# Hybrid layer of windowed attention, gated recurrence, cross-attention, projection and layer norm

A Trainium2 kernel in Tile, and a series of changes to it. Each change is traced through the code, then its result is given.

The kernel projects 256 tokens and 256 memory rows through weight blocks, runs cross-attention, a gated matrix recurrence and windowed attention, gates their outputs, projects them and normalises the result. Weights and activations arrive by DMA into `raws`, and `split` turns each into a high part (ScalarE) and a low part (VectorE), which TensorE multiplies into `acc` PSUM tiles. `fetch` keeps three weights in `ready`, and `pump` runs queued `stages`, mostly the small attention and gate steps, between groups of large matmuls. Long-lived tiles share the 34 slots of tag `u` in `unit`, and a slot passes on when every accessor of its tile has finished. `in_order` finally chains each engine's instructions in the order in which the code traced them.

## The inputs

The reference program's inputs, by name, type and shape:

~~~text
x: float32 [1, 256, 4096]
mem: float32 [1, 256, 4096]
w_in: float32 [4096, 11272]
conv_w: float32 [4, 1024]
conv_b: float32 [1024]
b_i: float32 [4]
b_f: float32 [4]
m_norm_g: float32 [1024]
rel_bias: float32 [32, 16]
sinks: float32 [16]
w_mem_kv: float32 [4096, 2048]
w_out: float32 [4096, 4096]
ln_g: float32 [4096]
ln_b: float32 [4096]
~~~

## The kernel

This version passes the check below.

~~~python
import math
from collections import deque
from contextlib import ExitStack
from functools import partial
import concourse.bass as bass
import concourse.tile as tile
from concourse import mybir
from concourse._compat import with_exitstack
F32 = mybir.dt.float32
F32R = mybir.dt.float32r
AF = mybir.ActivationFunctionType
ALU = mybir.AluOpType
AX = mybir.AxisListType
P = 128
D = 4096
T = 256
KT = D // P
NEG = -1.0e30
ALPHA = 2.0 ** 0.25
LN_EPS = 1e-5
HEAD_NORM_EPS = 1e-6
LOOK = 2
HELD = 8
WARM = 2
QS = 128 ** -0.5
XS = 256 ** -0.5
A_Q, A_K, A_V, A_Z = 0, 2048, 2560, 3072
M_Q, M_K, M_V, M_I, M_F, M_O, M_Z = 5120, 5632, 6144, 7168, 7172, 7176, 8200
C_Q, C_Z = 9224, 10248
K_ORDER = list(range(16, 24)) + list(range(24, 32)) + list(range(0, 16))
@with_exitstack
def hybrid_layer(ctx, tc, t, out):
    nc = tc.nc
    PSUM = bass.MemoryType.PSUM
    const = ctx.enter_context(tc.tile_pool(name="const", bufs=1))
    unit = ctx.enter_context(tc.tile_pool(name="unit", bufs=34))
    raws = ctx.enter_context(tc.tile_pool(name="raws", bufs=4))
    his = ctx.enter_context(tc.tile_pool(name="his", bufs=3))
    los = ctx.enter_context(tc.tile_pool(name="los", bufs=3))
    half = ctx.enter_context(tc.tile_pool(name="half", bufs=6))
    quarter = ctx.enter_context(tc.tile_pool(name="quarter", bufs=6))
    small = ctx.enter_context(tc.tile_pool(name="small", bufs=2))
    dram = ctx.enter_context(tc.tile_pool(name="dram", bufs=1, space=bass.MemoryType.DRAM))
    acc = ctx.enter_context(tc.tile_pool(name="acc", bufs=4, space=PSUM))
    att = ctx.enter_context(tc.tile_pool(name="att", bufs=4, space=PSUM))
    def U(name, shape=(P, 4, 256), dt=F32):
        return unit.tile(list(shape), dt, name=name, tag="u")
    def H(name, shape=(P, 2, 256), dt=F32):
        return half.tile(list(shape), dt, name=name, tag="h")
    def Q(name, shape=(P, T), dt=F32):
        return quarter.tile(list(shape), dt, name=name, tag="q")
    def psum(name, shape):
        tl = att.tile([P, 512], F32, name=name, tag="att")
        n = 1
        for s in shape[1:]:
            n *= s
        v = tl[: shape[0], :n]
        if len(shape) == 3:
            v = v.rearrange("p (a b) -> p a b", a=shape[1])
        elif len(shape) == 4:
            v = v.rearrange("p (a b c) -> p a b c", a=shape[1], b=shape[2])
        return v
    wr, wc, wv = t["w_rows"], t["w_cols"], t["w_mv"]
    stream, ready, stages = deque(), deque(), deque()
    clock = [0, 0]
    def split(hi, lo, raw):
        nc.scalar.copy(hi, raw)
        nc.vector.tensor_tensor(lo, raw, hi.bitcast(F32), op=ALU.subtract)
    def raw_tile():
        return raws.tile([P, 1024], F32, name="raw", tag="raw")
    def act_tile(c):
        return U(f"act{c}", (P, 2, 2, 256), F32R)
    def load_act(src, dst, c):
        raw = raw_tile()
        nc.sync.dma_start(raw, src[:, c * 1024:(c + 1) * 1024])
        for u in range(2):
            a = act_tile(u)
            split(a[:, :, 0], a[:, :, 1],
                  raw[:, u * 512:(u + 1) * 512].rearrange("p (a b) -> p a b", a=2))
            dst.append(a)
    def w_tiles(pool):
        if pool == "unit":
            return [U(nm, (P, 1024), F32R) for nm in ("hiu", "lou")]
        return [his.tile([P, 1024], F32R, name="hi", tag="hi"),
                los.tile([P, 1024], F32R, name="lo", tag="lo")]
    def load_w(src, shape, pool=""):
        n = shape[0] * shape[1]
        hi, lo = w_tiles(pool)
        raw = raw_tile()
        nc.sync.dma_start(raw[:, :n], src)
        split(hi[:, :n], lo[:, :n], raw[:, :n])
        return [v[:, :n].rearrange("p (a b) -> p a b", a=shape[0]) for v in (hi, lo)]
    def load_first(act, dst, w):
        ra, rw = raw_tile(), raw_tile()
        hi, lo = w_tiles("")
        a = [act_tile(0), act_tile(1)]
        for k in range(4):
            r = ra[:, k * 256:(k + 1) * 256]
            nc.sync.dma_start(r, act[:, k * 256:(k + 1) * 256])
            split(a[k // 2][:, k % 2, 0], a[k // 2][:, k % 2, 1], r)
            if k < 2:
                s = slice(k * 512, (k + 1) * 512)
                nc.sync.dma_start(rw[:, s], w[:, s])
                split(hi[:, s], lo[:, s], rw[:, s])
        dst.extend(a)
        ready.append([v.rearrange("p (a b) -> p a b", a=2) for v in (hi, lo)])
    def fetch(look=LOOK):
        while stream and len(ready) <= look:
            item = stream.popleft()
            if item[0] == "act":
                load_act(*item[1:])
            elif item[0] == "first":
                load_first(*item[1:])
            else:
                ready.append(load_w(*item[1:]))
        return ready.popleft()
    def later(fn, gap=2):
        stages.append((fn, gap, clock[0]))
    def pump():
        clock[0] += 1
        while stages and clock[0] >= stages[0][1] + max(stages[0][2], clock[1]):
            clock[1] = clock[0]
            stages.popleft()[0]()
    def flush():
        while stages:
            stages.popleft()[0]()
    def act_of(act, k):
        a = act[k // 2]
        return a[:, k % 2, 0], a[:, k % 2, 1]
    def mm3(o, xhl, w, kk, tok, cols, first, last):
        xh, xl = xhl
        wh, wl = w[0][:, kk, cols], w[1][:, kk, cols]
        nc.tensor.matmul(o, xh[:, tok], wh, start=first, stop=False)
        nc.tensor.matmul(o, xh[:, tok], wl, start=False, stop=False)
        nc.tensor.matmul(o, xl[:, tok], wh, start=False, stop=last)
    tiles = [slice(0, P), slice(P, T)]
    def rows_tiles():
        return [acc.tile([P, 512], F32, name=f"rows{i}", tag="acc") for i in range(2)]
    def rows_block(get, ncol):
        ps = rows_tiles()
        for g in range(16):
            w = fetch()
            for kk in range(2):
                n = 2 * g + kk
                for i in range(2):
                    mm3(ps[i][:, :ncol], get(n), w, kk, tiles[i], slice(0, ncol), n == 0, n == KT - 1)
            pump()
        return ps
    def cols_block(act, out):
        ps = acc.tile([P, 2, T], F32, name="cols", tag="acc")
        for g in range(4):
            wh, wl = fetch()
            for kk in range(8):
                k = 8 * g + kk
                a = act[k // 2][:, k % 2]
                nc.tensor.matmul(ps, wh[:, kk], a, start=(k == 0), stop=False)
                nc.tensor.matmul(ps[:, 0], wl[:, kk], a[:, 0], start=False, stop=(k == KT - 1))
            pump()
        low = Q("low")
        nc.scalar.copy(low, ps[:, 1])
        nc.vector.tensor_tensor(out, ps[:, 0], low, op=ALU.add)
        return out
    mem, x = [], []
    mem_k, x_k = partial(act_of, mem), partial(act_of, x)
    def plan_rows(b, n=1):
        stream.extend(("w", wr[bb, g], (2, 512)) for bb in range(b, b + n) for g in range(16))
    def plan_cols(b, n):
        stream.extend(("w", wc[bb, g], (8, P)) for bb in range(b, b + n) for g in range(4))
    stream.append(("first", t["memT"], mem, wr[0, 0]))
    for g in range(1, 16):
        if g % 2 == 0:
            stream.append(("act", t["memT"], mem, g // 2))
        stream.append(("w", wr[0, g], (2, 512)))
    plan_rows(1)
    for j in range(8):
        for g in range(4):
            stream.append(("w", wc[j, g], (8, P)))
            if j < 5 and g == 0:
                stream.append(("act", t["xT"], x, j))
            if j == 7 and g > 0:
                stream.append(("act", t["xT"], x, 4 + g))
    plan_cols(8, 8)
    stream.extend(("w", wv[b, g], (2, 344)) for b in range(3) for g in range(16))
    plan_cols(16, 8)
    plan_rows(2, 4)
    plan_cols(24, 4)
    plan_rows(6)
    plan_cols(28, 40)
    plan_rows(7, 7)
    stream.extend(("w", wr[14, g], (2, 512), "unit" if g >= 11 else "") for g in range(16))
    idle = H("idle", (P, 512))
    nc.vector.memset(idle, 0.0)
    ips = psum("idle_ps", (P, 512))
    for _ in range(WARM):
        nc.tensor.matmul(ips, idle[:, :P], idle, start=True, stop=True)
    memv = [[U(f"memv{i}{v}", (P, 1024), F32R) for v in "hl"] for i in range(2)]
    for b in range(2):
        ps = rows_block(mem_k, 512)
        for i in range(2):
            split(*[v[:, b * 512:(b + 1) * 512] for v in memv[i]], ps[i])
    def cload(name, shape, src):
        c = const.tile(list(shape), F32, name=name)
        nc.gpsimd.dma_start(c, src)
        return c
    ident = cload("ident", (P, P), t["ident"])
    causal = cload("causal", (P, P), t["causal"])
    sel = cload("sel", (4, 4, P), t["sel"])
    sink = cload("sink", (P, 16), t["sinks"].partition_broadcast(P))
    convw = cload("convw", (P, 8, 4), t["conv_w"])
    convb = cload("convb", (P, 8), t["conv_b"])
    bi, bf = cload("bi", (4, 1), t["b_i"]), cload("bf", (4, 1), t["b_f"])
    buck = cload("buck", (33, 384), t["buckets"])
    rb = const.tile([33, 16], F32, name="rb")
    nc.gpsimd.dma_start(rb[:32], t["rel_bias"])
    nc.gpsimd.dma_start(rb[32:33], t["neg"])
    ones4 = const.tile([4, P], F32, name="ones4")
    nc.vector.memset(ones4, 1.0)
    bias_d = const.tile([16, 384], F32, name="bias_d")
    bias_dram = [dram.tile([4, P, 384], F32, name=f"bias_dram{g}") for g in range(4)]
    def bias_stage():
        ps = psum("bias_ps", (16, 384))
        nc.tensor.matmul(ps, rb, buck, start=True, stop=True)
        nc.scalar.copy(bias_d, ps)
    def bias_spread(g):
        nc.gpsimd.dma_start(bias_dram[g], bias_d[4 * g:4 * g + 4].unsqueeze(1).to_broadcast([4, P, 384]))
    later(bias_stage)
    for g in range(4):
        later(partial(bias_spread, g), 8)
    def load_bias(g):
        b = U(f"bias{g}")
        src = bass.AP(bias_dram[g].tensor, bias_dram[g].offset + 127,
                      [[383, P], [P * 384, 4], [1, 256]])
        nc.gpsimd.dma_start(b, src)
        return b
    def pair(name, n=4, w=T):
        return [U(f"{name}{v}", (P, n, w), F32R) for v in "hl"]
    def product3(o, lhs, rhs, first=True, last=True):
        nc.tensor.matmul(o, lhs[0], rhs[0], start=first, stop=False)
        nc.tensor.matmul(o, lhs[0], rhs[1], start=False, stop=False)
        nc.tensor.matmul(o, lhs[1], rhs[0], start=False, stop=last)
    memk = [pair(f"memk{i}") for i in range(2)]
    def cols_split(act, dst, j):
        z = cols_block(act, Q("z"))
        split(dst[0][:, j], dst[1][:, j], z)
    for j in range(8):
        cols_split(mem, memk[j // 4], j % 4)
    cq = [pair(f"cq{i}") for i in range(2)]
    co = [U(f"co{i}") for i in range(2)]
    def cross_head(h):
        p, pT = H("c_p"), [H(f"c_pT{v}", dt=F32R) for v in "hl"]
        def scores():
            sc = psum("c_sc", (P, 2, 256))
            for i in range(2):
                for d in range(2):
                    j = 2 * h + d
                    product3(sc[:, i], [v[:, j % 4, i * P:(i + 1) * P] for v in cq[j // 4]],
                             [v[:, j % 4] for v in memk[j // 4]], d == 0, d == 1)
            nm = small.tile([P, 2], F32, name="c_nm")
            nc.vector.tensor_reduce(nm, sc, axis=AX.X, op=ALU.max, negate=True)
            nc.vector.tensor_scalar_mul(nm, nm, XS)
            ssum = small.tile([P, 2], F32, name="c_sum")
            for i in range(2):
                nc.scalar.activation(p[:, i], sc[:, i], AF.Exp, bias=nm[:, i:i + 1], scale=XS,
                                     accum_out=ssum[:, i:i + 1])
            rs = small.tile([P, 2], F32, name="c_rs")
            nc.vector.reciprocal(rs, ssum)
            for i in range(2):
                nc.vector.tensor_scalar_mul(p[:, i], p[:, i], rs[:, i:i + 1])
        def turn():
            tp = psum("c_tp", (P, 2, 2, P))
            for m in range(2):
                for i in range(2):
                    nc.tensor.transpose(tp[:, m, i], p[:, i, m * P:(m + 1) * P], ident)
            split(*[v.rearrange("p a b -> p (a b)") for v in pT], tp.rearrange("p a b c -> p (a b c)"))
        def values():
            o = psum("c_o", (P, 2, 256))
            for d in range(2):
                s = slice(h * 256 + d * P, h * 256 + (d + 1) * P)
                for m in range(2):
                    product3(o[:, d], [v[:, s] for v in memv[m]], [v[:, m] for v in pT], m == 0, m == 1)
            nc.vector.tensor_copy(co[h // 2][:, (h % 2) * 2:(h % 2) * 2 + 2], o)
        later(scores)
        later(turn)
        later(values)
    for j in range(8):
        cols_split(x, cq[j // 4], j % 4)
        if j % 2:
            cross_head(j // 2)
    vext = [U(f"vext{i}", (P, 4, 257)) for i in range(2)]
    gate = [small.tile([P, 8], F32, name=f"gate{i}", bufs=1) for i in range(2)]
    for i in range(2):
        nc.gpsimd.memset(vext[i][:, :, 256:257], 1.0)
    for b in range(3):
        ps = rows_block(x_k, 344)
        lo, hi = b * 344, (b + 1) * 344
        for i in range(2):
            for h in range(4):
                s, e = max(lo, h * 256), min(hi, (h + 1) * 256)
                if s < e:
                    nc.scalar.copy(vext[i][:, h, s - h * 256:e - h * 256], ps[i][:, s - lo:e - lo])
            if b == 2:
                nc.vector.tensor_copy(gate[i], ps[i][:, 336:344])
    g4_units = []
    def g4(name, n=T):
        if n == 1:
            return small.tile([4, 1], F32, name=name, bufs=1)
        k = len(g4_units)
        g4_units.append(U(f"g4_{k // 4}", (4, 4, T)) if k % 4 == 0 else g4_units[k - k % 4])
        return g4_units[k][:, k % 4, :n]
    ig, fg, cc, rr = g4("ig"), g4("fg"), g4("cc"), g4("rr")
    bc, cm, en, mt = g4("bc"), g4("cm"), g4("en"), g4("mt")
    af, ef, uf, lnu = g4("af"), g4("ef"), g4("uf"), g4("lnu")
    ru, logf, inter = g4("ru"), g4("logf"), g4("inter")
    ga, wst, win = small.tile([4, P], F32, name="ga", bufs=1), g4("wst", P), \
        small.tile([4, P], F32, name="win", bufs=1)
    mloc, mnew, nmnew = g4("mloc", 1), g4("mnew", 1), g4("nmnew", 1)
    gcol = small.tile([P, 5, 4], F32, name="gcol", bufs=1)
    dec = U("dec", (P, 4, 2, P))
    def gates_turn():
        gps = psum("g_ps", (4, 2, T))
        for i in range(2):
            for k in range(2):
                nc.tensor.matmul(gps[:, k, i * P:(i + 1) * P], gate[i][:, 4 * k:4 * k + 4], ident,
                                 start=True, stop=True)
        nc.vector.tensor_scalar_add(ig, gps[:, 0], bi)
        nc.vector.tensor_scalar_add(fg, gps[:, 1], bf)
        nc.vector.scalar_tensor_tensor(af, fg, -1.0, fg, op0=ALU.mult, op1=ALU.max)
        nc.scalar.activation(ef, af, AF.Exp, scale=-1.0)
    def gates_u():
        nc.vector.tensor_scalar_add(uf, ef, 1.0)
        nc.scalar.activation(lnu, uf, AF.Ln)
        nc.vector.reciprocal(ru, uf)
        nc.vector.scalar_tensor_tensor(af, uf, 1.0, ef, op0=ALU.subtract, op1=ALU.subtract)
        nc.vector.tensor_tensor(af, af, ru, op=ALU.mult)
    def gates_log():
        nc.vector.tensor_tensor(lnu, lnu, af, op=ALU.subtract)
        nc.vector.scalar_tensor_tensor(logf, fg, 0.0, lnu, op0=ALU.min, op1=ALU.subtract)
        for c in range(2):
            s = slice(c * P, (c + 1) * P)
            nc.vector.tensor_tensor_scan(bc[:, s], ones4, logf[:, s], 0.0, op0=ALU.mult, op1=ALU.add)
        nc.vector.tensor_tensor(cc, ig, bc, op=ALU.subtract)
    def gates_max():
        for c in range(2):
            s = slice(c * P, (c + 1) * P)
            nc.vector.tensor_tensor_scan(cm[:, s], ones4, cc[:, s], -3.0e38, op0=ALU.mult, op1=ALU.max)
        nc.vector.tensor_scalar_add(ga, cc[:, :P], bc[:, P - 1:P])
        nc.vector.tensor_reduce(mloc, ga, axis=AX.X, op=ALU.max)
        nc.vector.tensor_tensor(mnew, mloc, bc[:, P - 1:P], op=ALU.max)
        nc.vector.tensor_scalar_mul(nmnew, mnew, -1.0)
        nc.scalar.activation(wst, ga, AF.Exp, bias=nmnew)
    def gates_exp():
        nc.vector.tensor_copy(inter[:, :P], bc[:, :P])
        nc.vector.tensor_scalar_add(inter[:, P:], bc[:, P:], mnew)
        nc.vector.tensor_tensor(mt, bc, cm, op=ALU.add)
        nc.vector.tensor_tensor(mt, mt, inter, op=ALU.max)
        nc.vector.tensor_tensor(rr, bc, mt, op=ALU.subtract)
        nc.vector.tensor_tensor(win, inter[:, P:], mt[:, P:], op=ALU.subtract)
        nc.scalar.activation(win, win, AF.Exp)
        nc.scalar.activation(en, mt, AF.Exp, scale=-1.0)
    def gates_cols():
        ps = psum("gcol", (P, 5, 4))
        for n, src in enumerate((cc[:, :P], cc[:, P:], en[:, :P], en[:, P:], wst)):
            nc.tensor.matmul(ps[:, n], src, ident[:4, :4], start=True, stop=True)
        nc.vector.tensor_copy(gcol, ps)
    def decay(hp):
        ps = psum("dec_ps", (P, 2, 256))
        for j in range(2):
            nc.tensor.matmul(ps[:, j], sel[:, 2 * hp + j], rr, start=True, stop=True)
        nc.vector.tensor_tensor(
            dec[:, 2 * hp:2 * hp + 2].rearrange("p a b c -> p (a b) c"),
            ps.rearrange("p a (b c) -> p (a b) c", b=2),
            causal.unsqueeze(1).to_broadcast([P, 4, P]), op=ALU.add)
        for h in (2 * hp, 2 * hp + 1):
            for c in range(2):
                nc.scalar.activation(dec[:, h, c], dec[:, h, c], AF.Exp, bias=gcol[:, c, h:h + 1])
    for fn in (gates_turn, gates_u, gates_log, gates_max, gates_exp, gates_cols):
        later(fn, 1)
    for hp in range(2):
        later(partial(decay, hp), 1)
    mq, mk = U("mq"), U("mk")
    for j in range(8):
        xp = Q("xp", (P, 259))
        nc.gpsimd.memset(xp[:, :3], 0.0)
        cols_block(x, xp[:, 3:])
        y = Q("conv")
        nc.vector.tensor_scalar_mul(y, xp[:, 3:259], convw[:, j, 3:4])
        for i in range(3):
            nc.vector.scalar_tensor_tensor(y, xp[:, i:i + T], convw[:, j, i:i + 1], y,
                                           op0=ALU.mult, op1=ALU.add)
        if j < 4:
            nc.scalar.activation(mq[:, j], y, AF.Silu, bias=convb[:, j:j + 1])
        else:
            nc.scalar.activation(y, y, AF.Silu, bias=convb[:, j:j + 1])
            nc.vector.tensor_scalar_mul(mk[:, j - 4], y, QS)
    kt = H("kt", (P, 4, P))
    state = U("state", (P, 4, 257))
    qw = H("qw", (P, 4, P))
    def keys_turn():
        ps = psum("kt_ps", (P, 4, P))
        for h in range(4):
            nc.tensor.transpose(ps[:, h], mk[:, h, :P], ident)
        nc.scalar.copy(kt, ps)
    def state_of(h):
        wvx = Q("wvx", (P, 257))
        nc.vector.tensor_scalar_mul(wvx, vext[0][:, h], gcol[:, 4, h:h + 1])
        def product():
            ps = psum("st_ps", (P, 257))
            nc.tensor.matmul(ps, kt[:, h], wvx, start=True, stop=True)
            nc.scalar.copy(state[:, h], ps)
        return product
    def states(hp):
        fns = [state_of(2 * hp), state_of(2 * hp + 1)]
        stages.appendleft((lambda: [f() for f in fns], 1, clock[0]))
    def weigh_queries():
        ps = psum("wi_ps", (P, 4, P))
        for h in range(4):
            nc.tensor.matmul(ps[:, h], sel[:, h], win, start=True, stop=True)
        nc.vector.tensor_tensor(qw, ps, mq[:, :, P:], op=ALU.mult)
    def m_scores(hp):
        ps = psum("ms_ps", (P, 2, 2, P))
        for j in range(2):
            for c in range(2):
                s = slice(c * P, (c + 1) * P)
                nc.tensor.matmul(ps[:, j, c], mk[:, 2 * hp + j, s], mq[:, 2 * hp + j, s],
                                 start=True, stop=True)
        dv = dec[:, 2 * hp:2 * hp + 2].rearrange("p a b c -> p (a b c)")
        nc.vector.tensor_tensor(dv, ps.rearrange("p a b c -> p (a b c)"), dv, op=ALU.mult)
    later(keys_turn)
    for hp in range(2):
        later(partial(states, hp), 1)
    later(weigh_queries)
    for hp in range(2):
        later(partial(m_scores, hp), 1)
    mo = [U(f"mo{i}") for i in range(2)]
    for b in range(2):
        ps = rows_block(x_k, 512)
        for i in range(2):
            nc.scalar.activation(mo[i][:, 2 * b:2 * b + 2], ps[i].rearrange("p (a b) -> p a b", a=2),
                                 AF.Sigmoid)
    flush()
    mng = U("mng")
    nc.gpsimd.dma_start(mng.rearrange("p a b -> p (a b)"), t["m_norm_g"].partition_broadcast(P))
    mvs = small.tile([P, 2, 2, 2, 2], F32, name="mvs", bufs=1)
    def m_head(i, h):
        ps = psum("mh_ps", (P, 257))
        nc.tensor.matmul(ps, dec[:, h, i], vext[i][:, h], start=True, stop=(i == 0))
        if i == 1:
            nc.tensor.matmul(ps, qw[:, h], state[:, h], start=False, stop=True)
        den = small.tile([P, 1], F32, name="den")
        nc.vector.tensor_scalar(den, ps[:, 256:257], -1.0, gcol[:, 2 + i, h:h + 1],
                                op0=ALU.mult, op1=ALU.max)
        nc.vector.tensor_tensor(den, ps[:, 256:257], den, op=ALU.max)
        nc.vector.reciprocal(den, den)
        nc.vector.scalar_tensor_tensor(mo[i][:, h], ps[:, :256], den, mo[i][:, h],
                                       op0=ALU.mult, op1=ALU.mult)
        st = small.tile([P, 6], F32, name="st")
        nc.vector.bn_stats(st, mo[i][:, h])
        nc.vector.bn_aggr(mvs[:, h // 2, h % 2, i], st)
    def m_norm(hp):
        rstd = rsqrt(nc, small, mvs[:, hp, :, :, 1], HEAD_NORM_EPS, (P, 2, 2))
        for h in (2 * hp, 2 * hp + 1):
            for i in range(2):
                nc.vector.tensor_scalar(mo[i][:, h], mo[i][:, h], mvs[:, hp, h % 2, i, 0:1],
                                        rstd[:, h % 2, i:i + 1], op0=ALU.subtract, op1=ALU.mult)
    mixh, mixl = [None] * 8, [None] * 8
    def mix_unit(c):
        mixh[c], mixl[c] = U(f"mixh{c}", dt=F32R), U(f"mixl{c}", dt=F32R)
    for hp in range(2):
        for h in (2 * hp, 2 * hp + 1):
            for i in range(2):
                later(partial(m_head, i, h), 2 if hp == 0 else 1)
        later(partial(m_norm, hp), 1)
    def m_mix(b, i, z):
        tp = psum("mt_ps", (P, 4, P))
        zf = z.rearrange("p a b -> p (a b)")
        for q in range(4):
            nc.tensor.transpose(tp[:, q], zf[:, q * P:(q + 1) * P], ident)
        hv = mixh[4 + b][:, :, i * P:(i + 1) * P]
        nc.scalar.copy(hv, tp)
        nc.vector.tensor_tensor(mixl[4 + b][:, :, i * P:(i + 1) * P], tp, hv.bitcast(F32),
                                op=ALU.subtract)
    def m_gate(b, ps, i):
        if i == 0:
            mix_unit(4 + b)
        z = H("mz")
        nc.scalar.activation(z, ps[i].rearrange("p (a b) -> p a b", a=2), AF.Silu)
        nc.vector.tensor_tensor(z, z, mng[:, 2 * b:2 * b + 2], op=ALU.mult)
        nc.vector.tensor_tensor(z, z, mo[i][:, 2 * b:2 * b + 2], op=ALU.mult)
        later(partial(m_mix, b, i, z))
    for b in range(2):
        ps = rows_block(x_k, 512)
        for i in range(2):
            later(partial(m_gate, b, ps, i), 1)
    ak = U("ak")
    for j in range(4):
        cols_block(x, ak[:, j])
    flush()
    av = pair("av", 2, 512)
    ps = rows_block(x_k, 512)
    for i in range(2):
        split(av[0][:, i], av[1][:, i], ps[i])
    ao = [None] * 4
    def swa_group(g, aq, bias):
        t0, t1 = H("t0", (P, 4, P)), U("t1")
        pT = [U(f"a_pT{v}", (P, 2, 512), F32R) for v in "hl"]
        pT0 = [H(f"a_pT0{v}", (P, 512), F32R) for v in "hl"]
        nm, se, ssum = (small.tile([P, 2, 4], F32, name=n) for n in ("a_nm", "a_se", "a_sum"))
        def scores():
            ps = psum("a_s0", (P, 4, P))
            for h in range(4):
                nc.tensor.matmul(ps[:, h], aq[:, h, :P], ak[:, g, :P], start=True, stop=True)
            nc.vector.scalar_tensor_tensor(t0, ps, QS, bias[:, :, P:], op0=ALU.mult, op1=ALU.add)
            for hp in range(2):
                ps = psum("a_s1", (P, 2, 256))
                for j in range(2):
                    nc.tensor.matmul(ps[:, j], aq[:, 2 * hp + j, P:], ak[:, g], start=True, stop=True)
                nc.vector.scalar_tensor_tensor(t1[:, 2 * hp:2 * hp + 2], ps, QS,
                                               bias[:, 2 * hp:2 * hp + 2], op0=ALU.mult, op1=ALU.add)
        def exps():
            nc.vector.tensor_reduce(nm[:, 0], t0, axis=AX.X, op=ALU.max, negate=True)
            nc.vector.tensor_reduce(nm[:, 1], t1, axis=AX.X, op=ALU.max, negate=True)
            sk = sink[:, 4 * g:4 * g + 4].unsqueeze(1).to_broadcast([P, 2, 4])
            nc.vector.scalar_tensor_tensor(nm, sk, -1.0, nm, op0=ALU.mult, op1=ALU.min)
            nc.vector.tensor_tensor(se, nm, sk, op=ALU.add)
            nc.scalar.activation(se, se, AF.Exp)
            for h in range(4):
                nc.scalar.activation(t0[:, h], t0[:, h], AF.Exp, bias=nm[:, 0, h:h + 1],
                                     accum_out=ssum[:, 0, h:h + 1])
        def exps1():
            for h in range(4):
                nc.scalar.activation(t1[:, h], t1[:, h], AF.Exp, bias=nm[:, 1, h:h + 1],
                                     accum_out=ssum[:, 1, h:h + 1])
        def norm():
            nc.vector.tensor_tensor(ssum, ssum, se, op=ALU.add)
            nc.vector.reciprocal(ssum, ssum)
            for n, tt in enumerate((t0, t1)):
                for h in range(4):
                    nc.vector.tensor_scalar_mul(tt[:, h], tt[:, h], ssum[:, n, h:h + 1])
        def turn():
            for src, dst in ((t0, pT0), (t1[:, :, :P], [v[:, 0] for v in pT]),
                             (t1[:, :, P:], [v[:, 1] for v in pT])):
                tp = psum("a_tp", (P, 4, P))
                for h in range(4):
                    nc.tensor.transpose(tp[:, h], src[:, h], ident)
                split(*dst, tp.rearrange("p a b -> p (a b)"))
        def values():
            o = ao[g] = U(f"ao{g}")
            vs = [[v[:, kt_, g * P:(g + 1) * P] for v in av] for kt_ in range(2)]
            ps = psum("a_o", (P, 512))
            product3(ps, vs[0], pT0)
            nc.scalar.copy(o[:, :, :P], ps.rearrange("p (a b) -> p a b", a=4))
            ps = psum("a_o", (P, 512))
            for kt_ in range(2):
                product3(ps, vs[kt_], [v[:, kt_] for v in pT], kt_ == 0, kt_ == 1)
            nc.vector.tensor_copy(o[:, :, P:], ps.rearrange("p (a b) -> p a b", a=4))
        for fn, gap in ((scores, 2), (exps, 1), (exps1, 1), (norm, 1), (turn, 1), (values, 2)):
            later(fn, gap)
    for g in range(4):
        bias = load_bias(g)
        aq = U("aq")
        for j in range(4):
            cols_block(x, aq[:, j])
        swa_group(g, aq, bias)
    def gated(o, c, q):
        y = cols_block(x, Q("y"))
        z = Q("z")
        nc.scalar.activation(z, y, AF.Silu)
        nc.vector.tensor_tensor(z, z, o, op=ALU.mult)
        split(mixh[c][:, q], mixl[c][:, q], z)
    for j in range(8):
        if j % 4 == 0:
            mix_unit(6 + j // 4)
        gated(co[j // 4][:, j % 4], 6 + j // 4, j % 4)
    flush()
    for j in range(16):
        if j % 4 == 0:
            mix_unit(j // 4)
        gated(ao[j // 4][:, j % 4], j // 4, j % 4)
    lng, lnb = [], []
    for c in range(4):
        for lst, nm_ in ((lng, "ln_g"), (lnb, "ln_b")):
            u = U(f"{nm_}{c}", (P, 1024))
            nc.gpsimd.dma_start(u, t[nm_][c * 1024:(c + 1) * 1024].partition_broadcast(P))
            lst.append(u)
    def mix_k(n):
        k = K_ORDER[n]
        return mixh[k // 4][:, k % 4], mixl[k // 4][:, k % 4]
    gbs = [H(f"gb{b}", (97, 512), F32R) for b in range(6)]
    gbq = [[Q(f"gb{b}{q}", (97, 256), F32R) for q in range(2)] for b in (6, 7)]
    def gain_rows(b):
        for q in range(2):
            s = slice((b % 2) * 512 + q * 256, (b % 2) * 512 + (q + 1) * 256)
            d = gbs[b][:, q * 256:(q + 1) * 256] if b < 6 else gbq[b - 6][q]
            g, v = lng[b // 2][:, s], lnb[b // 2][:, s]
            nc.scalar.copy(d[:64], g[:64])
            nc.vector.tensor_tensor(d[32:64], g[32:64], d[32:64].bitcast(F32), op=ALU.subtract)
            nc.scalar.copy(d[64:97], v[64:97])
            nc.vector.tensor_tensor(d[96:97], v[96:97], d[96:97].bitcast(F32), op=ALU.subtract)
    cols97 = []
    for i in range(2):
        col = small.tile([P, 97], F32, name=f"col{i}", bufs=1)
        nc.gpsimd.memset(col, 0.0)
        nc.gpsimd.memset(col[:, 64:65], 1.0)
        nc.gpsimd.memset(col[:, 96:97], 1.0)
        cols97.append(col)
    res = []
    stats = [small.tile([P, 8 + i, 6], F32, name=f"stats{i}", bufs=1) for i in range(2)]
    def residual(b, ps, i):
        r = res[b][:, i]
        nc.vector.scalar_tensor_tensor(r, r, ALPHA, ps[i], op0=ALU.mult, op1=ALU.add)
        nc.vector.bn_stats(stats[i][:, b], r)
    def gain(b, i=slice(0, 2)):
        r = res[b][:, i]
        g = lng[b // 2][:, (b % 2) * 512:(b % 2) * 512 + 512]
        if i == slice(0, 2):
            g = g.unsqueeze(1).to_broadcast([P, 2, 512])
        nc.vector.tensor_tensor(r, r, g, op=ALU.mult)
    def load_res(b):
        r = U(f"r{b}", (P, 2, 512))
        nc.sync.dma_start(r.rearrange("p a b -> p (a b)"), t["x_res"][b])
        res.append(r)
    def moments(i):
        mv = small.tile([P, 2], F32, name="mvo")
        nc.vector.bn_aggr(mv, stats[i].rearrange("p a b -> p (a b)"))
        rstd = rsqrt(nc, small, mv[:, 1:2], LN_EPS)
        nb = small.tile([P, 1], F32, name="nb")
        nc.vector.scalar_tensor_tensor(nb, mv[:, 0:1], -1.0, rstd, op0=ALU.mult, op1=ALU.mult)
        nbh = small.tile([P, 1], F32R, name="nbh")
        nc.vector.tensor_copy(nbh, nb)
        col = cols97[i]
        nbf = nbh.bitcast(F32)
        nc.vector.tensor_copy(col[:, 0:33:32], nbf.to_broadcast([P, 2]))
        nc.vector.tensor_scalar(col[:, 1:34:32], nb.to_broadcast([P, 2]), nbf, None, op0=ALU.subtract)
        return rstd, col
    def row_of(col):
        ps = psum("row_ps", (97, P))
        nc.tensor.transpose(ps, col, ident)
        row = small.tile([97, P], F32R, name="row")
        nc.vector.tensor_copy(row, ps)
        return row
    def normed(b, i, rstd, row):
        ps = psum("ln_ps", (P, 512))
        if b < 6:
            nc.tensor.matmul(ps, row, gbs[b], start=True, stop=True)
        else:
            for q in range(2):
                nc.tensor.matmul(ps[:, q * 256:(q + 1) * 256], row, gbq[b - 6][q], start=True, stop=True)
        r = res[b][:, i]
        nc.vector.scalar_tensor_tensor(r, r, rstd, ps, op0=ALU.mult, op1=ALU.add)
        store(b, i)
    def store(b, i):
        nc.sync.dma_start(out[i * P:(i + 1) * P, b * 512:(b + 1) * 512], res[b][:, i])
    for b in range(7):
        load_res(b)
        if b:
            later(partial(gain_rows, b - 1), 4)
        if b == 6:
            later(partial(gain_rows, 6), 4)
            later(partial(gain_rows, 7), 4)
        ps = rows_block(mix_k, 512)
        for i in range(2):
            residual(b, ps, i)
        gain(b)
    load_res(7)
    ps0 = acc.tile([P, 512], F32, name="last0", tag="acc")
    ps1 = [acc.tile([P, 256], F32, name=f"last1{q}", tag="acc") for q in range(2)]
    halves = [slice(0, 256), slice(256, 512)]
    held = []
    for g in range(16):
        w = fetch()
        for kk in range(2):
            n = 2 * g + kk
            mm3(ps0, mix_k(n), w, kk, tiles[0], slice(0, 512), n == 0, n == KT - 1)
            if g < 16 - HELD:
                for q in range(2):
                    mm3(ps1[q], mix_k(n), w, kk, tiles[1], halves[q], n == 0, False)
        if g >= 16 - HELD:
            held.append((g, w))
    residual(7, [ps0], 0)
    gain(7, 0)
    rstd, col = moments(0)
    done = 0
    for q in range(2):
        for g, w in held:
            for kk in range(2):
                n = 2 * g + kk
                mm3(ps1[q], mix_k(n), w, kk, tiles[1], halves[q], False, n == KT - 1)
            if q:
                if done == 0:
                    row = row_of(col)
                while done < 8 and done < 3 + g - held[0][0]:
                    normed(done, 0, rstd, row)
                    done += 1
    if True:
        r = res[7][:, 1]
        for q in range(2):
            s = halves[q]
            nc.vector.scalar_tensor_tensor(r[:, s], r[:, s], ALPHA, ps1[q], op0=ALU.mult, op1=ALU.add)
            nc.vector.bn_stats(stats[1][:, 7 + q], r[:, s])
        rstd, col = moments(1)
        row = row_of(col)
        gain(7, 1)
    for b in range(8):
        normed(b, 1, rstd, row)
    in_order(tc)
def in_order(tc):
    last = {}
    edge = mybir.DependencyInfo(mybir.DependencyClass.NoSync, mybir.DependencyReason.DATA)
    for i in list(tc.nc.cur_bb.bb.instructions):
        if i.engine in last:
            tc.add_manual_dep(i, last[i.engine], edge, reason="order")
        last[i.engine] = i.name
def rsqrt(nc, pool, var, eps, shape=(P, 1)):
    v, y, w = (pool.tile(list(shape), F32, name=n) for n in ("rs_v", "rs_y", "rs_w"))
    nc.vector.tensor_scalar_add(v, var, eps)
    nc.scalar.activation(y, v, AF.Sqrt)
    nc.vector.reciprocal(y, y)
    if shape == (P, 1):
        nc.vector.scalar_tensor_tensor(w, y, y, v, op0=ALU.mult, op1=ALU.mult)
    else:
        nc.vector.tensor_tensor(w, y, y, op=ALU.mult)
        nc.vector.tensor_tensor(w, w, v, op=ALU.mult)
    nc.vector.tensor_scalar(w, w, -0.5, 1.5, op0=ALU.mult, op1=ALU.add)
    nc.vector.tensor_tensor(y, y, w, op=ALU.mult)
    return y
def _buckets():
    import numpy as np
    one = np.zeros((33, 384), np.float32)
    for u in range(384):
        dist = 255 - u
        if not 0 <= dist < 128:
            one[32, u] = 1.0
            continue
        if dist < 16:
            b = dist
        else:
            b = 16 + int(np.float32(math.log(dist / 16.0)) / np.float32(math.log(8.0)) * np.float32(16))
        one[min(b, 31), u] = 1.0
    return one
def _layout(a):
    import numpy as np
    a = {k: np.asarray(v) for k, v in a.items()}
    w_in, w_kv, w_out = a["w_in"], a["w_mem_kv"], a["w_out"]
    def rows(w, width):
        n = w.shape[1] // width
        return w.reshape(16, 2, P, n, width).transpose(3, 0, 2, 1, 4).reshape(n, 16, P, 2 * width)
    def cols(w):
        n = w.shape[1] // P
        return w.reshape(4, 8, P, n, P).transpose(3, 0, 2, 1, 4).reshape(n, 4, P, 1024)
    wo = w_out.reshape(KT, P, D)[K_ORDER].reshape(D, D)
    xm = a["x"][0]
    d = {}
    d["w_rows"] = np.concatenate([
        rows(w_kv[:, 1024:], 512), rows(w_in[:, M_O:M_O + 1024], 512), rows(w_in[:, M_Z:M_Z + 1024], 512),
        rows(w_in[:, A_V:A_V + 512], 512), rows(wo, 512)])
    d["w_cols"] = np.concatenate([
        cols(w_kv[:, :1024]), cols(w_in[:, C_Q:C_Q + 1024]), cols(w_in[:, M_Q:M_Q + 1024]),
        cols(w_in[:, A_K:A_K + 512]), cols(w_in[:, A_Q:A_Q + 2048]), cols(w_in[:, C_Z:C_Z + 1024]),
        cols(w_in[:, A_Z:A_Z + 2048])])
    d["w_mv"] = rows(w_in[:, M_V:M_V + 1032], 344)
    for name, v in (("xT", xm), ("memT", a["mem"][0])):
        d[name] = v.T.reshape(KT, P, T).transpose(1, 0, 2).reshape(P, KT * T)
    d["x_res"] = xm.reshape(2, P, 8, 512).transpose(2, 1, 0, 3).reshape(8, P, 1024)
    d["conv_w"] = a["conv_w"].reshape(4, 8, P).transpose(2, 1, 0)
    d["conv_b"] = a["conv_b"].reshape(8, P).T
    d["b_i"], d["b_f"] = a["b_i"].reshape(4, 1), a["b_f"].reshape(4, 1)
    for name in ("m_norm_g", "rel_bias", "sinks", "ln_g", "ln_b"):
        d[name] = a[name]
    d["ident"] = np.eye(P, dtype=np.float32)
    d["causal"] = np.where(np.arange(P)[:, None] > np.arange(P)[None, :], np.float32(NEG), np.float32(0))
    d["sel"] = np.repeat(np.eye(4, dtype=np.float32)[:, :, None], P, axis=2)
    d["buckets"] = _buckets()
    d["neg"] = np.full((1, 16), NEG, np.float32)
    return {k: np.ascontiguousarray(v) for k, v in d.items()}
def kernel(**inputs):
    import concourse.bacc as bacc
    from concourse.bass_utils import run_bass_kernel_spmd
    nc = bacc.Bacc("TRN2", target_bir_lowering=False, num_devices=1)
    arrays, aps = {}, {}
    for name, a in _layout(inputs).items():
        arrays[f"in_{name}"] = a
        aps[name] = nc.dram_tensor(f"in_{name}", a.shape, mybir.dt.from_np(a.dtype), kind="ExternalInput").ap()
    out = nc.dram_tensor("out_y", (T, D), F32, kind="ExternalOutput").ap()
    with tile.TileContext(nc) as tc:
        hybrid_layer(tc, aps, out)
    r = run_bass_kernel_spmd(nc, [arrays], core_ids=[0])
    return r.results[0]["out_y"].reshape(1, T, D)
~~~

## The check

Each version is built for the chip and then run in the instruction-level simulator with its race detector on. The run must end, and the outputs must be finite and agree with the reference within bounds. A version can fail by a data race (a PSUM bank conflict among them), a semaphore race, a deadlock, NaN or inf, wrong values, a read of memory that it has not written, or a refusal by the build. The simulator fills memory that was never written with NaN and refuses most reads of bytes that still belong to an earlier tile. Tile gives a tile its slot at its first write; tiles of one tag take their slots in the order in which the code first writes them, while other ready work may be reordered; a deadlock over slots is found when the kernel is built.

## Change 1, to the kernel above

~~~diff
--- before.py
+++ after.py
@@ -175,10 +175,8 @@
     for j in range(8):
         for g in range(4):
             stream.append(("w", wc[j, g], (8, P)))
-            if j < 5 and g == 0:
+            if g == (1 if j == 7 else 0):
                 stream.append(("act", t["xT"], x, j))
-            if j == 7 and g > 0:
-                stream.append(("act", t["xT"], x, 4 + g))
     plan_cols(8, 8)
     stream.extend(("w", wv[b, g], (2, 344)) for b in range(3) for g in range(16))
     plan_cols(16, 8)
~~~

This change queues one `xT` chunk in each of the eight `memk` column blocks, where chunks 5 to 7 were all queued in the last block. Two things are to be checked: whether the 34 `unit` slots suffice for `mem`, `memv`, `memk` and `x` until the matmuls reading `mem` release theirs, and whether `x` is complete and in chunk order before the first `cq` block reads it.

`fetch` keeps three weights in `ready`, so a chunk queued behind `wc[j, 0]` is traced by the fetch that serves group 3 of block j-1. Chunk 5 therefore comes in group 3 of block 4. `mem` then holds 16 `unit` slots, `memv` 4, `memk[0]` 2 and `x` 12, which is 34. At the end of block 4 `split` writes `memk[1]` for the first time and needs a 35th. Every `mem` tile is read again through block 7, whose group 0 is the first to release one.

`in_order` chains all later ScalarE instructions behind that `nc.scalar.copy(hi, raw)`. Weights up to `wc[5, 1]` are split already; the copy for `wc[5, 2]` is chained behind the waiting one. TensorE stops at group 2 of block 5, never reaches block 7, and no slot comes free. Meanwhile `wc[5, 2]`, `wc[5, 3]`, `wc[6, 0]` and chunk 6 hold all four `raws` slots, and `wc[6, 1]` waits too.

`dst.append(a)` follows stream order, and chunk 7 is traced before the first `cq` block, so `x` would be ordered and complete. Execution cannot get there.

Verdict: it deadlocks.

Result: the version deadlocked.

~~~text
DeadlockException: Deadlock detected!
Tile memk1h_808 (needed by I-1328, InstTensorCopy from kernel.py::67) is waiting for a slot of tag 'u' of pool 'unit' (bufs=34); all of that tag's slots are held by act0_102, act0_1090, act0_1193, act0_1297, act0_130, act0_174, act0_218, act0_262, act0_306, act0_350, act0_394, act0_750, act0_883, act0_986, act1_103, act1_1093, act1_1196, act1_1300, act1_133, act1_177, act1_221, act1_265, act1_309, act1_353, act1_397, act1_753, act1_886, act1_989, memk0h_806, memk0l_807, memv0h_92, memv0l_93, memv1h_94, memv1l_95.
Tile raw_1408 (needed by I-1409, InstDMACopy from kernel.py::90) is waiting for a slot of tag 'raw' (without tag= or offset=, a tile's tag is its name) of pool 'raws' (bufs=4); all of that tag's slots are held by raw_1334, raw_1356, raw_1378, raw_1398.
[cut]
~~~

## Change 2, to the kernel above

~~~diff
--- before.py
+++ after.py
@@ -63,6 +63,7 @@
     wr, wc, wv = t["w_rows"], t["w_cols"], t["w_mv"]
     stream, ready, stages = deque(), deque(), deque()
     clock = [0, 0]
+    behind = [None]
     def split(hi, lo, raw):
         nc.scalar.copy(hi, raw)
         nc.vector.tensor_tensor(lo, raw, hi.bitcast(F32), op=ALU.subtract)
@@ -120,7 +121,8 @@
         clock[0] += 1
         while stages and clock[0] >= stages[0][1] + max(stages[0][2], clock[1]):
             clock[1] = clock[0]
-            stages.popleft()[0]()
+            with tc.issue_after(behind[0].ins):
+                stages.popleft()[0]()
     def flush():
         while stages:
             stages.popleft()[0]()
@@ -132,7 +134,7 @@
         wh, wl = w[0][:, kk, cols], w[1][:, kk, cols]
         nc.tensor.matmul(o, xh[:, tok], wh, start=first, stop=False)
         nc.tensor.matmul(o, xh[:, tok], wl, start=False, stop=False)
-        nc.tensor.matmul(o, xl[:, tok], wh, start=False, stop=last)
+        behind[0] = nc.tensor.matmul(o, xl[:, tok], wh, start=False, stop=last)
     tiles = [slice(0, P), slice(P, T)]
     def rows_tiles():
         return [acc.tile([P, 512], F32, name=f"rows{i}", tag="acc") for i in range(2)]
@@ -154,7 +156,7 @@
                 k = 8 * g + kk
                 a = act[k // 2][:, k % 2]
                 nc.tensor.matmul(ps, wh[:, kk], a, start=(k == 0), stop=False)
-                nc.tensor.matmul(ps[:, 0], wl[:, kk], a[:, 0], start=False, stop=(k == KT - 1))
+                behind[0] = nc.tensor.matmul(ps[:, 0], wl[:, kk], a[:, 0], start=False, stop=(k == KT - 1))
             pump()
         low = Q("low")
         nc.scalar.copy(low, ps[:, 1])
@@ -691,7 +693,7 @@
                 while done < 8 and done < 3 + g - held[0][0]:
                     normed(done, 0, rstd, row)
                     done += 1
-    if True:
+    with tc.high_priority():
         r = res[7][:, 1]
         for q in range(2):
             s = halves[q]
@@ -702,14 +704,6 @@
         gain(7, 1)
     for b in range(8):
         normed(b, 1, rstd, row)
-    in_order(tc)
-def in_order(tc):
-    last = {}
-    edge = mybir.DependencyInfo(mybir.DependencyClass.NoSync, mybir.DependencyReason.DATA)
-    for i in list(tc.nc.cur_bb.bb.instructions):
-        if i.engine in last:
-            tc.add_manual_dep(i, last[i.engine], edge, reason="order")
-        last[i.engine] = i.name
 def rsqrt(nc, pool, var, eps, shape=(P, 1)):
     v, y, w = (pool.tile(list(shape), F32, name=n) for n in ("rs_v", "rs_y", "rs_w"))
     nc.vector.tensor_scalar_add(v, var, eps)
@@ -781,7 +775,7 @@
         arrays[f"in_{name}"] = a
         aps[name] = nc.dram_tensor(f"in_{name}", a.shape, mybir.dt.from_np(a.dtype), kind="ExternalInput").ap()
     out = nc.dram_tensor("out_y", (T, D), F32, kind="ExternalOutput").ap()
-    with tile.TileContext(nc) as tc:
+    with tile.TileContext(nc, linearize=True) as tc:
         hybrid_layer(tc, aps, out)
     r = run_bass_kernel_spmd(nc, [arrays], core_ids=[0])
     return r.results[0]["out_y"].reshape(1, T, D)
~~~

This change removes `in_order`, builds with `linearize=True`, runs pumped stages under `tc.issue_after(behind[0].ins)`, and puts the final second-half statistics under `tc.high_priority()`. Two things are to be checked: whether the `tc.high_priority()` block and the `linearize=True` order admit one schedule without a cycle, and whether `behind[0]` names an already traced matmul whenever `pump` runs a stage.

The `tc.high_priority()` block stands behind the last `mm3` into `ps1` and uses only results traced before it, so its place in the order closes no cycle. `mm3` and `cols_block` assign `behind[0]` in every group, and `pump()` follows that group's matmuls. At every `pump()` the name therefore holds a traced matmul, and each edge points backward.

What decides is the `unit` pool. After block 4 of `memk`, `mem` holds 16 slots, `memv` 4, `memk` 4 and chunks 0 to 4 of `x` 10, which is all 34. Chunk 5 is queued behind `wc[7, 1]`. Because `fetch` fills `ready` to three weights, the call that serves group 0 of block 7 traces `load_act` for chunk 5 ahead of that group's matmuls. Its first `nc.scalar.copy(hi, raw)` needs a 35th slot.

The first `mem` tile to lose its last reader is `mem[0]`, in exactly that group 0; `memv`, `memk` and `x` have later readers. With `linearize=True` one order binds all engines, so those matmuls stand behind the copy. The copy waits for the slot, the slot for the matmuls, and the matmuls for the copy.

Verdict: it deadlocks.

Result: the version deadlocked.

~~~text
DeadlockException: Deadlock detected!
Tile act0_1517 (needed by I-1518, InstTensorCopy from kernel.py::68) is waiting for a slot of tag 'u' of pool 'unit' (bufs=34); all of that tag's slots are held by act0_102, act0_1090, act0_1193, act0_130, act0_174, act0_218, act0_262, act0_306, act0_350, act0_394, act0_750, act0_883, act0_986, act1_103, act1_1093, act1_1196, act1_133, act1_177, act1_221, act1_265, act1_309, act1_353, act1_397, act1_753, act1_886, act1_989, memk0h_806, memk0l_807, memk1h_808, memk1l_809, memv0h_92, memv0l_93, memv1h_94, memv1l_95.
If the tiles on a line above must be live at the same time, raise bufs= for their tag or give some of them another tag.
  line 778, in kernel: with tile.TileContext(nc, linearize=True) as tc:
~~~

## Change 3, to the kernel above

~~~diff
--- before.py
+++ after.py
@@ -63,6 +63,7 @@
     wr, wc, wv = t["w_rows"], t["w_cols"], t["w_mv"]
     stream, ready, stages = deque(), deque(), deque()
     clock = [0, 0]
+    behind = [None]
     def split(hi, lo, raw):
         nc.scalar.copy(hi, raw)
         nc.vector.tensor_tensor(lo, raw, hi.bitcast(F32), op=ALU.subtract)
@@ -120,7 +121,8 @@
         clock[0] += 1
         while stages and clock[0] >= stages[0][1] + max(stages[0][2], clock[1]):
             clock[1] = clock[0]
-            stages.popleft()[0]()
+            with tc.issue_after(behind[0].ins):
+                stages.popleft()[0]()
     def flush():
         while stages:
             stages.popleft()[0]()
@@ -132,7 +134,7 @@
         wh, wl = w[0][:, kk, cols], w[1][:, kk, cols]
         nc.tensor.matmul(o, xh[:, tok], wh, start=first, stop=False)
         nc.tensor.matmul(o, xh[:, tok], wl, start=False, stop=False)
-        nc.tensor.matmul(o, xl[:, tok], wh, start=False, stop=last)
+        behind[0] = nc.tensor.matmul(o, xl[:, tok], wh, start=False, stop=last)
     tiles = [slice(0, P), slice(P, T)]
     def rows_tiles():
         return [acc.tile([P, 512], F32, name=f"rows{i}", tag="acc") for i in range(2)]
@@ -154,7 +156,7 @@
                 k = 8 * g + kk
                 a = act[k // 2][:, k % 2]
                 nc.tensor.matmul(ps, wh[:, kk], a, start=(k == 0), stop=False)
-                nc.tensor.matmul(ps[:, 0], wl[:, kk], a[:, 0], start=False, stop=(k == KT - 1))
+                behind[0] = nc.tensor.matmul(ps[:, 0], wl[:, kk], a[:, 0], start=False, stop=(k == KT - 1))
             pump()
         low = Q("low")
         nc.scalar.copy(low, ps[:, 1])
@@ -175,10 +177,8 @@
     for j in range(8):
         for g in range(4):
             stream.append(("w", wc[j, g], (8, P)))
-            if j < 5 and g == 0:
+            if g == (1 if j == 7 else 0):
                 stream.append(("act", t["xT"], x, j))
-            if j == 7 and g > 0:
-                stream.append(("act", t["xT"], x, 4 + g))
     plan_cols(8, 8)
     stream.extend(("w", wv[b, g], (2, 344)) for b in range(3) for g in range(16))
     plan_cols(16, 8)
@@ -691,7 +691,7 @@
                 while done < 8 and done < 3 + g - held[0][0]:
                     normed(done, 0, rstd, row)
                     done += 1
-    if True:
+    with tc.high_priority():
         r = res[7][:, 1]
         for q in range(2):
             s = halves[q]
@@ -702,14 +702,6 @@
         gain(7, 1)
     for b in range(8):
         normed(b, 1, rstd, row)
-    in_order(tc)
-def in_order(tc):
-    last = {}
-    edge = mybir.DependencyInfo(mybir.DependencyClass.NoSync, mybir.DependencyReason.DATA)
-    for i in list(tc.nc.cur_bb.bb.instructions):
-        if i.engine in last:
-            tc.add_manual_dep(i, last[i.engine], edge, reason="order")
-        last[i.engine] = i.name
 def rsqrt(nc, pool, var, eps, shape=(P, 1)):
     v, y, w = (pool.tile(list(shape), F32, name=n) for n in ("rs_v", "rs_y", "rs_w"))
     nc.vector.tensor_scalar_add(v, var, eps)
@@ -781,7 +773,7 @@
         arrays[f"in_{name}"] = a
         aps[name] = nc.dram_tensor(f"in_{name}", a.shape, mybir.dt.from_np(a.dtype), kind="ExternalInput").ap()
     out = nc.dram_tensor("out_y", (T, D), F32, kind="ExternalOutput").ap()
-    with tile.TileContext(nc) as tc:
+    with tile.TileContext(nc, schedule_with_timeline_sim=True) as tc:
         hybrid_layer(tc, aps, out)
     r = run_bass_kernel_spmd(nc, [arrays], core_ids=[0])
     return r.results[0]["out_y"].reshape(1, T, D)
~~~

This change spreads the `xT` loads over all eight `memk` blocks, drops `in_order`, adds `tc.issue_after` and `tc.high_priority()`, and sets `schedule_with_timeline_sim=True`. Two things are to be checked: whether the matmuls that release `mem` can run while `unit` tiles for `memk` and `x` await slots, and whether the `issue_after` edges and the priority block leave every wait satisfiable.

Chunk 5 is traced in group 3 of block 4, so `mem` (16), `memv` (4), `memk[0]` (2) and `x` (12) fill the 34 slots before `memk[1]` is first written. That write waits for `mem[0]`, last read in group 0 of block 7. No printed line chains ScalarE or VectorE any more, so weight splits and the `low` copies and adds that are ready may pass the waiting copy.

Blocks 5 to 7 need no `unit` slot to reach that group. `z` of blocks 4 to 6 plus one `low` take 4 of 6 `quarter` slots, which lets `acc` drain. The `raw` tiles of chunks 6 and 7 hold two of four `raws`, leaving two for weights. Group 0 then releases `mem[0]` to `mem[3]`, enough for both halves of `memk[1]` and for chunk 6; group 1 releases those for chunk 7.

`pump()` follows matmuls that set `behind[0]`, so each `issue_after` edge points to an earlier TensorE instruction. The priority block reads only earlier results; `mvo`, `nb`, `nbh` and `row` have two slots for two uses, and the `att` tiles ahead of its `row_ps` are read and freed by the earlier `normed` calls. Every wait is met.

Verdict: it passes the check.

Result: the version passed the check.
